# A change to a kernel

A Trainium2 kernel in raw Bass for eight cores. Each change is traced through the code before it is run; then its result is given, and at the end why.

## The inputs

From the reference program:

~~~python
D_MODEL = 1024
BATCH = 16
SEQ = 256
DEPTH = 1
DEC_BATCH = 8
DEC_SEQ = 2048
PAST_LEN = 256
GRID_W = 64
HEAD_DIM = 64
NA_HEADS = 8
NA_ROWS = 8
NA_COLS = 16
SWA_HEADS = 8
SWA_KV_HEADS = 2
SWA_GROUPS = SWA_HEADS // SWA_KV_HEADS
SWA_WINDOW = 128
BLOCK = 128
FFN_DIM = 2816
ROPE_BASE = 10000.0
EPS = 1e-6
NEG_INF = -1e30
N_MOD = 9
NA_WIDTH = NA_HEADS * HEAD_DIM
SWA_Q_WIDTH = SWA_HEADS * HEAD_DIM
SWA_KV_WIDTH = SWA_KV_HEADS * HEAD_DIM
IN_SPLITS = (NA_WIDTH, 2 * NA_WIDTH, 3 * NA_WIDTH,
             3 * NA_WIDTH + SWA_Q_WIDTH,
             3 * NA_WIDTH + SWA_Q_WIDTH + SWA_KV_WIDTH,
             3 * NA_WIDTH + SWA_Q_WIDTH + 2 * SWA_KV_WIDTH)
IN_COLS = IN_SPLITS[-1] + 2 * D_MODEL
def setup_inputs(seed: int = 0) -> dict:
    key = jax.random.key(seed)
    ks = jax.random.split(key, 32)
    nrm = lambda k, shape, s: jax.random.normal(k, shape, jnp.float32) * s
    D, F = D_MODEL, FFN_DIM
    return {
        "x_prompt": nrm(ks[0], (BATCH, SEQ, D), 1.0),
        "x_sample": nrm(ks[1], (DEC_BATCH, DEC_SEQ, D), 1.0),
        "cache_na_k": nrm(ks[2], (DEC_BATCH, DEPTH, PAST_LEN, NA_HEADS, HEAD_DIM), 1.0),
        "cache_na_v": nrm(ks[3], (DEC_BATCH, DEPTH, PAST_LEN, NA_HEADS, HEAD_DIM), 1.0),
        "cache_swa_k": nrm(ks[4], (DEC_BATCH, DEPTH, PAST_LEN, SWA_KV_HEADS, HEAD_DIM), 1.0),
        "cache_swa_v": nrm(ks[5], (DEC_BATCH, DEPTH, PAST_LEN, SWA_KV_HEADS, HEAD_DIM), 1.0),
        "c": nrm(ks[6], (DEC_BATCH, D), 1.0),
        "c_ctx": nrm(ks[7], (D,), 1.0),
        "w_ada": nrm(ks[8], (DEPTH, D, N_MOD * D), 0.5 * D ** -0.5),
        "b_ada": nrm(ks[9], (DEPTH, N_MOD * D), 0.01),
        "norm_ffn1": 1.0 + nrm(ks[10], (DEPTH, D), 0.01),
        "ffn1_w_gate": nrm(ks[11], (DEPTH, D, F), D ** -0.5),
        "ffn1_w_up": nrm(ks[12], (DEPTH, D, F), D ** -0.5),
        "ffn1_w_down": nrm(ks[13], (DEPTH, F, D), F ** -0.5),
        "norm_mix": 1.0 + nrm(ks[14], (DEPTH, D), 0.01),
        "w_in": nrm(ks[15], (DEPTH, D, IN_COLS), D ** -0.5),
        "na_rel_bias": nrm(ks[16], (DEPTH, NA_HEADS, 2 * NA_ROWS - 1, 2 * NA_COLS - 1), 0.1),
        "swa_sink": nrm(ks[17], (DEPTH, SWA_HEADS), 0.5),
        "w_branch_na": nrm(ks[18], (DEPTH, NA_WIDTH, D), NA_WIDTH ** -0.5),
        "w_branch_swa": nrm(ks[19], (DEPTH, SWA_Q_WIDTH, D), SWA_Q_WIDTH ** -0.5),
        "w_out": nrm(ks[20], (DEPTH, D, D), D ** -0.5),
        "norm_ffn2": 1.0 + nrm(ks[21], (DEPTH, D), 0.01),
        "ffn2_w_gate": nrm(ks[22], (DEPTH, D, F), D ** -0.5),
        "ffn2_w_up": nrm(ks[23], (DEPTH, D, F), D ** -0.5),
        "ffn2_w_down": nrm(ks[24], (DEPTH, F, D), F ** -0.5),
        "norm_final": 1.0 + nrm(ks[25], (D,), 0.01),
    }
~~~

## The kernel

This version passes the check below. Parts that the changes do not touch are left out, as marked.

~~~python
import numpy as np
from contextlib import ExitStack
import concourse.bass as bass
import concourse.mybir as mybir
from concourse.bass_utils import run_bass_kernel_spmd
F32 = mybir.dt.float32
BF16 = mybir.dt.bfloat16
AF = mybir.ActivationFunctionType
ALU = mybir.AluOpType
D = 1024
FF = 2816
NCH = 8
NF = 22
T = 2560
TS = 2048
TILE = 512
NT = 5
# ... lines 18 to 49 left out
        self.br, self.c, self.kind, self.t, self.n = br, c, kind, t, n
# ... lines 51 to 53 left out
        self.first = self.final = False
# ... lines 55 to 78 left out
def build():
    nc = bass.Bass("TRN2", target_bir_lowering=False)
    def din(name, shape):
        return nc.dram_tensor(name, shape, F32, kind="ExternalInput").ap()
    def dout(name, shape):
        return nc.dram_tensor(name, shape, F32, kind="ExternalOutput").ap()
    x_fm = din("x_fm", [NT, 128, 4096])
    prm_in = din("prm_in", [128, 120])
    sink_in = din("sink", [8])
    w_ada = din("w_ada", [18, 128, 4096])
    f1w = din("f1w", [NG, 128, 6144])
    f2w = din("f2w", [NG, 128, 6144])
    wv_na = din("wv_na", [128, 4096])
    wqk_na = din("wqk_na", [4, 128, 2048])
    wq_sw = din("wq_sw", [128, 4096])
    wk_sw = din("wk_sw", [128, 2048])
    wv_sw = din("wv_sw", [128, 1024])
    w_mg = din("w_mg", [NCH, 128, 3072])
    w_out = din("w_out", [128, 8192])
# ... lines 98 to 105 stand in the diff
    nk_na = dout("nk_na", [4, 128, 512])
    nv_na = dout("nv_na", [4, 128, 512])
# ... lines 108 to 112 left out
    plan = []
# ... lines 114 to 126 left out
    stores = {}
    for blk in range(16, 20):
# ... lines 129 to 134 left out
    def feed_forward(ph):
        pend = None
        for g in range(NG):
            for t in range(NT):
# ... lines 139 to 141 left out
                for j in range(G):
                    for half in range(2):
                        what = ("gate", "up")[half]
# ... lines 145 to 181 left out
    for t in range(NT):
        if t == 1:
            norm(1, 4)
        for b in range(4):
            proj("vn", 0, 4 * t + b)
            if t == 1:
                plan.append(("nm", 1, 4, range(2 * b, 2 * b + 2)))
# ... lines 189 to 195 stand in the diff
        slots["turn"] += 1
        before, slots[i] = slots[i], user
# ... lines 198 to 200 left out
        b, before = slot(uses)
        for j, key in enumerate(keys):
# ... lines 203 to 207 left out
    for br in range(2):
# ... lines 209 to 213 left out
        for i in range(len(queue) + LOOK):
            if i < len(queue):
# ... lines 216 to 221 left out
                if s.first:
                    units.append(s)
                s.unit = len(units) - 1
# ... lines 225 to 230 stand in the diff
                    if br == 0:
                        fillers([("qn", s.c + 1, s.t), ("kn", s.c + 1, s.t)] if s.c < 3 else [("vs", 0, s.t)])
# ... lines 233 to 238 stand in the diff
            plan.append(("mg", dc, t))
    for t in range(NT):
# ... lines 241 to 254 left out
    with ExitStack() as st:
        def sem(name):
            return st.enter_context(nc.semaphore(name))
        ps_full = [sem(f"ps_full{i}") for i in range(8)]
        ps_free = [sem(f"ps_free{i}") for i in range(8)]
        d_prm, d_sink, d_band = sem("d_prm"), sem("d_sink"), sem("d_band")
        d_x = [sem(f"d_x{i}") for i in range(NT)]
        d_ada = [sem(f"d_ada{i}") for i in range(3)]
        d_ws = [sem(f"d_ws{i}") for i in range(2)]
        d_spill = [sem(f"d_spill{i}") for i in range(NT)]
        d_xt2 = [sem(f"d_xt2_{i}") for i in range(NT)]
        d_wvn, d_wqn, d_wsk, d_wvs = [sem(n) for n in ("d_wvn", "d_wks", "d_wqs", "d_wvs")]
        d_wqk = [sem(f"d_wqk{i}") for i in range(2)]
        d_bias = [sem(f"d_bias{i}") for i in range(2)]
        d_ck, d_cv, d_wo = sem("d_ck"), sem("d_cv"), sem("d_wo")
        d_cs = [sem(f"d_cs{i}") for i in range(2)]
# ... lines 271 to 281 stand in the diff
        ps = st.enter_context(nc.psum_tensor("ps", [128, 8, 512], F32))
        banks = [ps[:, i, :] for i in range(8)]
# ... lines 284 to 286 left out
        def put(name, shape, dt, offset=None):
            size = sizes[dt] * int(np.prod(shape[1:]))
            if offset is None:
                offset = at[0]
                at[0] += -(-size // 32) * 32
            assert offset + size <= 229344, (name, offset + size)
            return nc.alloc_sbuf_tensor_at(name, shape, dt, offset=offset)
        hT = put("hT", [128, NCH, T], BF16)
# ... lines 295 to 305 stand in the diff
        R0 = at[0]
        badaT = prm[:, 0:72]
        gains = prm[:, 72:96].rearrange("p (i c) -> p i c", i=3)
        gfin = prm[:, 96:104]
        condT = prm[:, 104:120].rearrange("p (k c) -> p c k", k=2)
        xT = put("xT", [128, NT, NCH, TILE], F32, R0)
        actb = [put(f"actb{i}", [128, 2, 512], BF16, R0 + 81920 + 2048 * i) for i in range(3)]
        sgb = [put(f"sgb{i}", [128, 512], F32, R0 + 88064 + 2048 * i) for i in range(2)]
        adas = [put(f"adas{i}", [128, 4096], BF16, R0 + 92160 + 8192 * i) for i in range(3)]
# ... lines 315 to 319 left out
        w_g = [put(f"w_g{i}", [128, 3072], BF16, W0 + (18432, 0)[i]) for i in range(2)]
        yT = put("yT", [128, NCH, T], BF16, R0)
# ... lines 322 to 339 stand in the diff
        mT = put("mT", [128, NT, NCH, TILE], BF16, R0 + 49152)
        wo = put("wo", [128, NCH, D], BF16, R0 + 90112)
        def tsl(t):
            return slice(t * TILE, (t + 1) * TILE)
        def kind(t):
# ... lines 345 to 359 left out
        def grid(ap):
            return ap.rearrange("p (r c) -> p r c", c=64)
        def rects(s):
            out, off = [], 0
# ... lines 364 to 369 left out
        def s_banks(s):
            return ps[:, s.slot:s.slot + 2, 0:s.n]
        def p_tile(s):
            return sqb[:, 2 * (s.no % 4):2 * (s.no % 4) + 2, 0:s.n]
# ... lines 374 to 389 stand in the diff
                    e.wait_ge(l_full, s.bias_no + 1)
                else:
                    e.wait_ge(p_full, s.no + 1)
            def fill(u, pairs):
# ... lines 394 to 398 left out
                for i, (out, lhs, rhs) in enumerate(pairs):
                    mm = e.matmul(out, lhs, rhs, start=(i == 0), stop=(i == n - 1))
                mm.then_inc(ps_full[u.b], 1)
            for p in plan:
                what = p[0]
                if what == "ada":
                    piece = p[1]
                    u = u_ada[piece]
                    if piece == 0:
                        e.wait_ge(a_sct, 1)
# ... lines 409 to 413 left out
                    for jj in range(4):
                        for k in range(8):
                            mm = e.matmul(pm[:, jj, :], wv[:, k, jj * 128:(jj + 1) * 128], scT[:, k, :], start=(k == 0),
                                          stop=(k == 7), skip_group_check=True)
                    mm.then_inc(ps_full[u.b], 1)
                elif what == "st":
# ... lines 420 to 426 stand in the diff
                        e.wait_ge(sq_full, (ph * NT + t) * NCH + c + 1)
                        mm = e.matmul(banks[u.b], ones_b[:], sqb[:, c, :], start=(c == 0), stop=(c == 7))
                        mm.then_inc(sq_free if c < 7 else ps_full[u.b], 1)
                elif what in ("gate", "up"):
# ... lines 431 to 438 left out
                    for c in range(NCH):
                        if g == 0 and j == 0 and what == "gate":
                            e.wait_ge(h_done, (ph * NT + t) * NCH + c + 1)
                        mm = e.matmul(banks[u.b], wv[:, c, j * 128:(j + 1) * 128], hT[:, c, tsl(t)], start=(c == 0),
                                      stop=(c == 7))
                    mm.then_inc(ps_full[u.b], 1)
                elif what == "dn":
# ... lines 446 to 454 left out
                    for j in range(G):
                        mm = e.matmul(banks[u.b], wdv[:, j, dc * 128:(dc + 1) * 128], actb[k % 3][:, j, :], start=(j == 0),
                                      stop=(j == G - 1))
                    mm.then_inc(ps_full[u.b], 1)
                elif what == "pj":
# ... lines 460 to 472 left out
                    elif name in ("qn", "kn"):
                        if t == 0:
                            e.wait_ge(d_wqk[i % 2], 16 * (i // 2 + 1))
                        at0 = 0 if name == "qn" else 128
# ... lines 477 to 482 left out
                    else:
# ... lines 484 to 488 left out
                        for b in range(4):
                            k0 = t * TILE + b * 128
                            for k in range(NCH):
                                mm = e.matmul(banks[u.b][:, b * 128:(b + 1) * 128], hT[:, k, k0:k0 + 128], w_vs[:, k, :],
                                              start=(k == 0), stop=(k == 7), skip_group_check=True)
                        mm.then_inc(ps_full[u.b], 1)
                elif what == "S":
# ... lines 496 to 519 left out
                    todo = []
# ... lines 521 to 532 left out
                    else:
                        off = 0
# ... lines 535 to 538 left out
                    for i, (off, n, kk, qq) in enumerate(todo):
                        for hh in range(2):
                            lo = slice(hh * 64, hh * 64 + 64)
                            mm = e.matmul(ps[:, s.slot + hh, off:off + n], kk[lo], qq[lo], start=(i == 0), stop=True,
                                          skip_group_check=True)
                    mm.then_inc(s_full, 1)
                elif what == "PV":
                    s = p[1]
                    if s.first:
# ... lines 548 to 557 stand in the diff
                            e.wait_ge(ps_free[u.b], u.done)
                            e.wait_ge(ps_free[v.b], v.done)
# ... lines 560 to 566 stand in the diff
                    elif s.kind == "pr":
                        for i in range(2):
                            todo.append((i * 256, 256, 16 + 2 * i + s.m, slice(i * 256, (i + 1) * 256)))
# ... lines 570 to 572 left out
                    else:
                        off = 0
                        for mb, n0, n1 in s.parts:
                            n = 128 * (n1 - n0 + 1)
                            todo.append((off, n, mb, slice((n0 - 4 * s.t) * 128, (n1 + 1 - 4 * s.t) * 128)))
# ... lines 578 to 588 stand in the diff
                    w = w_g[dc % 2]
                    wgv = w[:, 0:2048].rearrange("p (k n) -> p k n", k=8)
# ... lines 591 to 593 left out
                    if dc == 0 and t == 0:
                        e.wait_ge(y_done, len(units))
# ... lines 596 to 600 left out
                elif what == "wo":
# ... lines 602 to 605 left out
                    for dc in range(NCH):
                        u = u_wo[t, dc]
                        fill(u, [(banks[u.b], wo[:, k, dc * 128:(dc + 1) * 128], mT[:, t, k, :]) for k in range(NCH)])
        def act(e):
# ... lines 610 to 622 stand in the diff
                what = p[0]
                if what == "sq":
# ... lines 625 to 641 left out
                elif what == "st":
# ... lines 643 to 645 left out
                    if 3 <= n < 18:
                        e.wait_ge(tm_full, (n - 2) * NCH)
                    elif n >= 18:
                        e.wait_ge(fin_norm, (n - 17) * NCH)
                    e.activation(rstd[:, n % 3, :], banks[u.b], AF.Ln, bias=EPS, scale=1.0).then_inc(ps_free[u.b], 1)
                    e.wait_ge(ps_free[u.b], u.done)
                    e.activation(rstd[:, n % 3, :], rstd[:, n % 3, :], AF.Exp, scale=-0.5).then_inc(rs_exp, 1)
                elif what == "nm" and p[1] < 3:
                    ph, t, cs = p[1:]
                    for c in cs:
                        i = (ph * NT + t) * NCH + c
                        e.wait_ge(tm_full, i + 1)
                        e.activation(hT[:, c, tsl(t)], tmpn[:, i % 4, :], AF.Identity,
                                     bias=scal[:, ph, 1, c, kind(t):kind(t) + 1], scale=1.0).then_inc(h_done, 1)
                elif what == "gate":
# ... lines 661 to 668 left out
                    e.activation(sgb[i % 2][:], banks[ug.b], AF.Silu).then_inc(ps_free[ug.b], 1)
                elif what == "pj":
                    name, i, t = key = p[1:]
                    u = u_pj[key]
                    if key in stores:
# ... lines 674 to 681 stand in the diff
                elif what == "S":
                    s = p[1]
                    if s.no >= 4:
                        old = steps[s.no - 4]
                        if old.final:
                            e.wait_ge(o_full, old.unit + 1)
                        else:
                            e.wait_ge(p_free, old.no - old.unit + 1)
                    if s.kind in ("na", "band"):
                        e.wait_ge(l_full, s.bias_no + 1)
                        e.activation(p_tile(s), l_tile(s), AF.Exp).then_inc(p_full, 1)
# ... lines 693 to 713 stand in the diff
                    n = dc * NT + t
                    bg1, bg2, bb1, bb2 = u_mg[dc, t]
                    if n == 0:
                        e.wait_ge(y_done, len(units))
                    if n >= 2:
                        e.wait_ge(m_done, n - 1)
                    for u, i in ((bg1, 0), (bg2, 2)):
                        e.wait_ge(ps_full[u.b], u.full)
                        e.activation(tmpn[:, i + n % 2, :], banks[u.b], AF.Sigmoid).then_inc(ps_free[u.b], 1)
        def dve(e):
            def shift_scale(ph, piece):
# ... lines 725 to 728 left out
                e.tensor_copy(scal[:, ph, 1, :, :], modT[:, 3 * ph * 8:(3 * ph + 1) * 8, :]).then_inc(v_sc, 1)
            def gate(ph, piece):
                u = u_ada[piece]
                e.wait_ge(ps_free[u.b], u.done)
# ... lines 733 to 738 stand in the diff
                if what == "ada":
# ... lines 740 to 743 left out
                    e.tensor_tensor(modT[:, 4 * piece:4 * piece + 4, :], pm,
                                    badaT[:, 4 * piece:4 * piece + 4].unsqueeze(2).to_broadcast([128, 4, 2]),
                                    ALU.add).then_inc(ps_free[u.b], 1)
                    if piece == 3:
                        shift_scale(0, 3)
                        e.wait_ge(v_sc, 1)
                    if piece == 5:
                        gate(0, 5)
                        e.wait_ge(v_sc, 2)
                    if piece == 11:
                        shift_scale(1, 11)
                        gate(1, 11)
                        e.wait_ge(v_sc, 4)
                    if piece == 17:
                        shift_scale(2, 17)
                        gate(2, 17)
                        e.wait_ge(v_sc, 6)
                elif what == "nm":
# ... lines 762 to 765 left out
                    for c in cs:
                        if ph == 3:
                            e.scalar_tensor_tensor(xT[:, t, c, :], xT[:, t, c, :], gfin[:, c:c + 1], rstd[:, n % 3, :], ALU.mult,
                                                   ALU.mult).then_inc(fin_norm, 1)
# ... lines 770 to 775 left out
                elif what == "up":
# ... lines 777 to 786 left out
                    e.tensor_tensor(actb[k % 3][:, j, :], banks[bu.b], sgb[i % 2][:], ALU.mult).then_inc(ps_free[bu.b], 1)
                elif what == "dn":
# ... lines 789 to 797 left out
                    e.scalar_tensor_tensor(xT[:, t, dc, :], banks[u.b], scal[:, ph, 2, dc, kind(t):kind(t) + 1],
                                           xT[:, t, dc, :], ALU.mult, ALU.add).then_inc(ps_free[u.b], 1)
                elif what == "pj":
# ... lines 801 to 804 left out
                    e.wait_ge(ps_full[u.b], u.full)
# ... lines 806 to 818 stand in the diff
                        else:
# ... lines 820 to 829 stand in the diff
                            e.wait_ge(o_full, steps[steps_end[0, 3] - 1].unit + 1)
                        if name == "qs" and i >= 2 and t == 0:
                            e.wait_ge(o_full, steps[steps_end[1, i - 2] - 1].unit + 1)
                        if t == 4:
                            e.tensor_copy(dst, banks[u.b]).then_inc(ps_free[u.b], 1)
# ... lines 835 to 844 left out
                elif what == "S" and p[1].kind in ("na", "band"):
                    s = p[1]
                    k = s.bias_no
                    if s.kind == "band":
                        if s.c == 0 and s.t == 0:
                            e.wait_ge(d_band, 16)
# ... lines 851 to 856 left out
                    if k >= 2:
                        e.wait_ge(p_full, biased[k - 2].no + 1)
                    e.scalar_tensor_tensor(l_tile(s), s_banks(s), 0.125, table, ALU.mult, ALU.add).then_inc(l_full, 1)
                elif what == "PV" and p[1].final:
                    s = p[1]
                    n = s.unit
                    if n == 0:
# ... lines 864 to 873 stand in the diff
                    bg1, bg2, bb1, bb2 = u_mg[dc, t]
# ... lines 875 to 881 stand in the diff
                        e.tensor_tensor(tmpn[:, i + n % 2, :], banks[ub.b], tmpn[:, i + n % 2, :], ALU.mult
# ... lines 883 to 885 left out
                    e.tensor_tensor(mT[:, t, dc, :], tmpn[:, n % 2, :], tmpn[:, 2 + n % 2, :], ALU.add).then_inc(m_done, 1)
                elif what == "wo":
                    t = p[1]
                    e.wait_ge(d_xt2[t], 16)
                    for dc in range(NCH):
                        u = u_wo[t, dc]
                        e.wait_ge(ps_full[u.b], u.full)
                        e.scalar_tensor_tensor(xT[:, t, dc, :], banks[u.b], scal[:, 1, 2, dc, kind(t):kind(t) + 1],
                                               xT[:, t, dc, :], ALU.mult, ALU.add).then_inc(ps_free[u.b], 1)
        def pool(e):
# ... lines 896 to 913 left out
            def bias_load(c):
                e.dma_start(out=bias[c % 2][:].rearrange("p h n -> p (h n)"), in_=bias_in[c]).then_inc(d_bias[c % 2], 16)
# ... lines 916 to 936 left out
            qk_load(0)
# ... lines 938 to 951 stand in the diff
                    e.wait_ge(d_spill[1], 16)
# ... lines 953 to 960 left out
            e.wait_ge(tm_full, 2 * NT * NCH)
            for t in range(NT):
# ... lines 963 to 975 stand in the diff
            e.dma_start(out=w_qs[:].rearrange("p k n -> p (k n)"), in_=wq_sw).then_inc(d_wsk, 16)
            e.dma_start(out=w_ks[:].rearrange("p k n -> p (k n)"), in_=wk_sw).then_inc(d_wqn, 16)
            e.dma_start(out=w_vs[:].rearrange("p k n -> p (k n)"), in_=wv_sw).then_inc(d_wvs, 16)
            u = u_pj["kn", 0, 4]
            e.wait_ge(ps_full[u.b], u.full)
# ... lines 981 to 992 stand in the diff
                            qk_load(3)
                        if s.c < 2:
# ... lines 995 to 1003 stand in the diff
                        mg_load(1)
                    if s.br == 1 and s.t == 4 and s.c == 3:
                        e.dma_start(out=wo[:].rearrange("p k n -> p (k n)"), in_=w_out).then_inc(d_wo, 16)
                elif what == "pj" and p[1] in ("qs", "ks") and p[3] < 4:
                    name, i, t = key = p[1:]
                    u, n = u_pj[key], rope_no[key]
                    dst = qs[i % 2][:, tsl(t)] if name == "qs" else ks[:, i, tsl(t)]
# ... lines 1011 to 1015 left out
                    e.tensor_tensor(dst, ropet[:, 2 * (n % 2), :], ropet[:, 2 * (n % 2) + 1, :], ALU.add).then_inc(r_done, 1)
# ... lines 1017 to 1020 left out
        def sp(e):
            e.dma_start(out=prm[:], in_=prm_in).then_inc(d_prm, 16)
# ... lines 1023 to 1027 left out
            e.wait_ge(d_ws[1], 16)
            x_load(2)
# ... lines 1030 to 1036 stand in the diff
                e.dma_start(out=scrX[t], in_=xT[:, t].rearrange("p c n -> p (c n)")).then_inc(d_spill[t], 16)
            def store(key):
# ... lines 1039 to 1046 stand in the diff
                    src = kvst[n % 2].rearrange("p (b n) -> p b n", n=128)
                else:
                    dst, src = nk_sw[key[1]], kvst[n % 2][0:64, :]
                e.dma_start(out=dst, in_=src).then_inc(d_kv[n % 2], 16)
# ... lines 1051 to 1054 left out
            for c in range(4):
                store(("kn", c, 4))
                if c == 3:
                    e.wait_ge(o_full, steps[steps_end[0, 2] - 1].unit + 1)
# ... lines 1059 to 1073 left out
            for t in range(NT):
                for h in range(2):
                    e.wait_ge(fin_norm, 8 * t + 4 * h + 4)
# ... lines 1077 to 1084 stand in the diff
                pe(e)
            @block.scalar
# ... lines 1087 to 1138 left out
    return np.concatenate(dr, axis=1), np.concatenate(dc, axis=1), np.concatenate(ok, axis=1)
# ... lines 1140 to 1142 left out
def _prep(x_prompt, x_sample, cache_na_k, cache_na_v, cache_swa_k, cache_swa_v, c, c_ctx,
# ... lines 1144 to 1147 left out
    tight = np.ascontiguousarray
# ... lines 1149 to 1153 left out
        return tight(np.concatenate([gate, up, down], axis=2))
# ... lines 1155 to 1166 left out
        mg.append(np.concatenate([rows(gates).reshape(128, 2048), rows(branches, 4).reshape(128, 1024)], axis=1))
# ... lines 1168 to 1171 left out
    shared = {
# ... lines 1173 to 1175 left out
        "wv_na": tight(rows(w[:, 1024:1536]).reshape(128, 4096)), "wqk_na": tight(np.stack([rows(a).reshape(128, 2048) for a in wqk])),
        "wq_sw": tight(rows(w[:, 1536:2048]).reshape(128, 4096)), "wk_sw": tight(rows(wks).reshape(128, 2048)),
        "wv_sw": tight(rows(w[:, 2176:2304]).reshape(128, 1024)), "w_mg": tight(np.stack(mg)),
        "w_out": tight(rows(f(w_out)[0]).reshape(128, 8192)),
        "bias": tight(table.reshape(4, 2, 128, BIAS_N).transpose(0, 2, 1, 3).reshape(4, 128, 2 * BIAS_N)),
        "sink": f(swa_sink)[0],
    }
    shared.update(_consts())
    vectors = [f(b_ada)[0], f(norm_ffn1)[0], f(norm_mix)[0], f(norm_ffn2)[0], f(norm_final)]
    cc, cx = f(c), f(c_ctx)
    cnk, cnv, csk, csv = f(cache_na_k), f(cache_na_v), f(cache_swa_k), f(cache_swa_v)
    in_maps = []
    for i in range(8):
        m = dict(shared)
        x = np.concatenate([x_sample[i], x_prompt[2 * i], x_prompt[2 * i + 1]], axis=0)
        m["x_fm"] = tight(x.reshape(NT, TILE, 8, 128).transpose(0, 3, 2, 1).reshape(NT, 128, 4096))
        m["prm_in"] = tight(np.concatenate(vectors + [cc[i], cx], axis=0).reshape(120, 128).T)
# ... lines 1193 to 1200 stand in the diff
    if "nc" not in _NC_CACHE:
        _NC_CACHE["nc"] = build()
# ... lines 1203 to 1218 left out
~~~

## The check

Each version is built for the chip and then run in the instruction-level simulator with its race detector on. The run must end, and the outputs must be finite and agree with the reference within bounds. A version can fail by a data race, a semaphore race, a deadlock, NaN or inf, wrong values, a read of memory that it has not written, or a refusal by the build. The simulator fills memory that was never written with NaN and refuses most reads of bytes that still belong to an earlier tile. The race detector takes semaphore waits and drains, with what follows from them, as order. Queue order serves between TensorE's matmuls and transposes, except in the row-tile case below; on another engine it does not order a compute instruction's write after an earlier compute instruction's read, whatever the distance. It also counts as data races, when nothing orders them, two engines on one PSUM bank and 32-partition quadrant, reads included; two matmuls from different row tiles of one tiling mode into one bank and quadrant; and two Pool instructions in which different Q7 cores both read or both write the same 16 partitions, the cores being counted from each operand's start partition. A wait on an engine's compute instruction covers its earlier compute instructions. Most reads of SBUF or PSUM bytes last written under another tensor's name are refused, padding included.

## Change 1, to the kernel above

~~~diff
--- before.py
+++ after.py
@@ -98,8 +98,8 @@
     bias_in = din("bias", [4, 128, 2 * BIAS_N])
     ck_na = din("ck_na", [128, 1024])
     ck_sw = din("ck_sw", [128, 512])
-    cv_na = din("cv_na", [128, 2, 512])
-    cv_sw = din("cv_sw", [128, 2, 128])
+    cv_na = din("cv_na", [128, 1024])
+    cv_sw = din("cv_sw", [128, 256])
     c_cs = din("c_cs", [4, 128, 1024])
     c_band = din("c_band", [128, 1536])
     y_fm = dout("y_fm", [NT, 128, 4096])
@@ -189,7 +189,7 @@
         proj("qn", 0, t)
         proj("kn", 0, t)
     before_att = list(B.freed)
-    steps, units, biased, steps_end = [], [], [], {}
+    steps, units, biased, steps_end, ended = [], [], [], {}, []
     slots = {"turn": 0, 0: None, 1: None, 2: None}
     def slot(user):
         i = slots["turn"] % 3
@@ -225,6 +225,8 @@
                 s.slot, s.prev = slot(s)
                 steps_end[br, s.c] = len(steps)
                 plan.append(("S", s))
+                if ended:
+                    plan.append(("div", ended.pop()))
             if i >= LOOK:
                 s = queue[i - LOOK]
                 if s.first:
@@ -233,6 +235,9 @@
                     elif s.c < 3:
                         fillers([("qs", s.c + 1, s.t)])
                 plan.append(("PV", s))
+                if s.final:
+                    ended.append(s)
+        plan.append(("div", ended.pop()))
     for dc in range(NCH):
         for t in range(NT):
             u_mg[dc, t] = [B.ring("mg", range(4)) for _ in range(4)]
@@ -271,11 +276,12 @@
         d_mg = [sem(f"d_mg{i}") for i in range(2)]
         d_kv = [sem(f"d_kv{i}") for i in range(2)]
         d_y = sem("d_y")
-        v_set, v_sc, a_sct, a_es, m_set, m_set2 = [sem(n) for n in ("v_set", "v_sc", "a_sct", "a_es", "m_set", "m_set2")]
+        v_set, v_sc, a_sct, a_es = [sem(n) for n in ("v_set", "v_sc", "a_sct", "a_es")]
+        d_st = [sem(f"d_st{i}") for i in range(4)]
         sq_full, sq_free = sem("sq_full"), sem("sq_free")
         rs_exp, tm_full, h_done, fin_norm = sem("rs_exp"), sem("tm_full"), sem("h_done"), sem("fin_norm")
         s_full, l_full, p_full, p_free = sem("s_full"), sem("l_full"), sem("p_full"), sem("p_free")
-        o_full, o_ln, o_ev, o_rec, y_done = [sem(n) for n in ("o_full", "o_ln", "o_ev", "o_rec", "y_done")]
+        o_full, o_ev, o_ln, o_rec, y_done = [sem(n) for n in ("o_full", "o_ev", "o_ln", "o_rec", "y_done")]
         r_dve, r_mul, r_done = sem("r_dve"), sem("r_mul"), sem("r_done")
         hp_done = sem("hp_done")
         m_done, m_sg = sem("m_done"), sem("m_sg")
@@ -295,11 +301,12 @@
         W0 = at[0]
         wslot = [put(f"wslot{i}", [128, 6144], BF16) for i in range(2)]
         ones_b = put("ones_b", [128, 128], BF16)
+        one64 = put("one64", [128, 64], BF16)
         scal = put("scal", [128, 3, 3, NCH, 2], F32)
         prm = put("prm", [128, 120], F32)
         modT = put("modT", [128, 72, 2], F32)
         scT = put("scT", [128, NCH, 2], BF16)
-        es = put("es", [128, 8], F32)
+        es = put("es", [128, 4], F32)
         sqb = put("sqb", [128, NCH, 512], BF16)
         rstd = put("rstd", [128, 3, 512], F32)
         tmpn = put("tmpn", [128, 4, 512], F32)
@@ -322,18 +329,18 @@
         bias = [put(f"bias{i}", [128, 2, BIAS_N], BF16, R0 + (40960, 25600)[i]) for i in range(2)]
         qn = [put(f"qn{i}", [128, T], BF16, R0 + (81920, 56320)[i]) for i in range(2)]
         kn = [put(f"kn{i}", [128, T], BF16, R0 + (87040, 61440)[i]) for i in range(2)]
-        osb = [put(f"osb{i}", [128, 512], F32, R0 + 66560 + 2048 * i) for i in range(2)]
-        kvst = [rstd[:, 2, :], put("kvst", [128, 512], F32, R0 + 70656)[:]]
+        osb = put("osb", [128, 2, 2, 512], F32, R0 + 66560)
+        kvst = [rstd[:, 2, :], put("kvst", [128, 512], F32, R0 + 74752)[:]]
+        vst = [put(f"vst{i}", [128, 512], F32, R0 + 56320 + 2048 * i) for i in range(4)]
         band = put("band", [128, 3, TILE], BF16, R0 + 110592)
         ropet = put("ropet", [128, 4, 512], F32, R0 + 102400)
         hP = put("hP", [128, 4, NCH, TILE], BF16, R0)
-        vn = put("vn", [128, 16, 768], BF16, R0 + 92160)
-        vnp = put("vnp", [128, 4, 768], BF16, R0 + 72704)
-        cvn = put("cvn", [128, 2, 768], BF16, R0 + 116736)
-        ckn = put("ckn", [128, 4, 256], BF16, R0 + 119808)
-        cks = put("cks", [128, 2, 256], BF16, R0 + 78848)
-        cvs = put("cvs", [128, 2, 384], BF16, R0 + 79872)
-        vs = put("vs", [128, 20, 384], BF16, R0 + 40960)
+        vn = put("vn", [128, 20, 512], BF16, R0 + 92160)
+        cvn = put("cvn", [128, 2, 512], BF16, R0 + 116736)
+        ckn = put("ckn", [128, 4, 256], BF16, R0 + 118784)
+        cks = put("cks", [128, 2, 256], BF16, R0 + 76800)
+        cvs = put("cvs", [128, 2, 128], BF16, R0 + 77824)
+        vs = put("vs", [128, 20, 128], BF16, R0 + 40960)
         csT = put("csT", [128, 2, 2, TILE], F32, R0 + 81920)
         ks = put("ks", [128, 2, T], BF16, R0 + 92160)
         qs = [put(f"qs{i}", [128, T], BF16, R0 + (56320, 61440)[i]) for i in range(2)]
@@ -374,16 +381,10 @@
         def l_tile(s):
             return tmpn[:, 2 * (s.bias_no % 2):2 * (s.bias_no % 2) + 2, 0:s.n]
         def values(s, hh, blk):
-            at0 = 192 * (s.c if s.br == 0 else s.c // 2) + 64 * hh
+            at0 = 128 * s.c + 64 * hh if s.br == 0 else 64 * (s.c // 2)
             if s.kind == "ctx":
-                return (cvn if s.br == 0 else cvs)[:, s.m, at0:at0 + 128]
-            if s.br == 1:
-                return vs[:, blk, at0:at0 + 128]
-            return vn[:, blk, at0:at0 + 128] if blk < 16 else vnp[:, blk - 16, at0:at0 + 128]
-        def two_of(ap, n):
-            return bass.AP(ap.tensor, ap.offset, [list(ap.ap[0]), [192, n], [128, 2], [1, 64]])
-        def ones_of(ap, n):
-            return bass.AP(ap.tensor, ap.offset + 64, [list(ap.ap[0]), [192, n], [1, 64]])
+                return (cvn if s.br == 0 else cvs)[:, s.m, at0:at0 + 64]
+            return (vn if s.br == 0 else vs)[:, blk, at0:at0 + 64]
         def pe(e):
             def step_read(s):
                 if s.kind in ("na", "band"):
@@ -420,7 +421,7 @@
                     ph, t = p[1:]
                     u = u_st[ph, t]
                     if (ph, t) == (0, 0):
-                        e.wait_ge(v_set, 1)
+                        e.wait_ge(v_set, 2)
                     if u.need:
                         e.wait_ge(ps_free[u.b], u.need)
                     for c in range(NCH):
@@ -548,10 +549,9 @@
                         if s.unit == 0:
                             for b in (4, 5):
                                 e.wait_ge(ps_free[b], before_att[b])
-                            e.wait_ge(d_cv, 128)
-                            e.wait_ge(m_set, 24)
+                            e.wait_ge(d_cv, 32)
                         else:
-                            e.wait_ge(o_ev, 2 * s.unit)
+                            e.wait_ge(o_ev, s.unit)
                         if s.br == 0 and s.c == 0:
                             u = u_pj["vn", 0, min(4 * s.t + 7, 15) if s.t < 4 else 19]
                             v = u_pj["vn", 0, min(4 * s.t + 6, 14) if s.t < 4 else 18]
@@ -560,7 +560,6 @@
                         if s.br == 1 and s.c == 0 and s.t == 0:
                             u = u_pj["vs", 0, 4]
                             e.wait_ge(ps_free[u.b], u.done)
-                            e.wait_ge(m_set2, 20)
                     todo = []
                     if s.kind == "ctx":
                         todo.append((0, TILE, None, slice(None)))
@@ -578,11 +577,13 @@
                             off += n
                     e.wait_ge(p_full, s.no + 1)
                     for i, (off, n, blk, where) in enumerate(todo):
-                        for hh in range(2):
-                            o = banks[4 + hh]
-                            out = grid(o)[:, where[0], where[1]] if s.kind == "na" else o[:, where]
-                            mm = e.matmul(out, values(s, hh, blk), p_tile(s)[:, hh, off:off + n],
-                                          start=s.first and i == 0, stop=s.final and i == len(todo) - 1, skip_group_check=True)
+                        for b in (4, 5):
+                            for hh in range(2):
+                                o = banks[b][64 * hh:64 * hh + 64, :]
+                                out = grid(o)[:, where[0], where[1]] if s.kind == "na" else o[:, where]
+                                mm = e.matmul(out, values(s, hh, blk) if b == 4 else one64[:], p_tile(s)[:, hh, off:off + n],
+                                              start=s.first and i == 0, stop=s.final and i == len(todo) - 1,
+                                              skip_group_check=True)
                     mm.then_inc(o_full if s.final else p_free, 1)
                 elif what == "mg":
                     dc, t = p[1:]
@@ -610,13 +611,19 @@
             def store(key):
                 u, n = u_pj[key], stores[key]
                 e.wait_ge(ps_full[u.b], u.full)
-                if n == 0:
-                    e.wait_ge(d_spill[4], 16)
-                    e.wait_ge(tm_full, 2 * NT * NCH)
-                if n >= 2:
-                    e.wait_ge(d_kv[n % 2], 16 * (n // 2))
                 lo = slice(0, 64) if key[0] == "ks" else slice(0, 128)
-                e.copy(kvst[n % 2][lo, :], banks[u.b][lo, :]).then_inc(ps_free[u.b], 1)
+                if n < 4:
+                    if n == 0:
+                        for t in (3, 4):
+                            e.wait_ge(d_spill[t], 16)
+                    buf = vst[n]
+                else:
+                    if n == 4:
+                        e.wait_ge(tm_full, 2 * NT * NCH)
+                    if n >= 6:
+                        e.wait_ge(d_kv[n % 2], 16 * ((n - 4) // 2))
+                    buf = kvst[n % 2]
+                e.copy(buf[lo, :], banks[u.b][lo, :]).then_inc(ps_free[u.b], 1)
             e.wait_ge(d_prm, 16)
             e.activation(scT[:], condT, AF.Silu).then_inc(a_sct, 1)
             for p in plan:
@@ -674,8 +681,7 @@
                         store(key)
                     elif name == "vn" and t % 2 == 1:
                         e.wait_ge(ps_full[u.b], u.full)
-                        e.copy(two_of(vn[:, t, :], 4), banks[u.b].rearrange("p (c j n) -> p c j n", c=4, j=2)
-                               ).then_inc(ps_free[u.b], 1)
+                        e.copy(vn[:, t, :], banks[u.b]).then_inc(ps_free[u.b], 1)
                     elif name == "qn" and i == 0:
                         e.wait_ge(ps_full[u.b], u.full)
                         e.copy(qn[0][:, tsl(t)], banks[u.b]).then_inc(ps_free[u.b], 1)
@@ -693,21 +699,19 @@
                     else:
                         e.wait_ge(s_full, s.no + 1)
                         e.activation(p_tile(s), s_banks(s), AF.Exp, scale=0.125).then_inc(p_full, 1)
-                elif what == "PV" and p[1].final:
+                elif what == "div":
                     s = p[1]
                     n = s.unit
                     if n == 0:
-                        e.wait_ge(d_sink, 16)
+                        e.wait_ge(d_sink, 32)
                         e.activation(es[:], es[:], AF.Exp).then_inc(a_es, 1)
                         e.wait_ge(a_es, 1)
                     if n >= 2:
                         e.wait_ge(y_done, n - 1)
-                    e.wait_ge(o_full, n + 1)
-                    for hh in range(2):
-                        lo, hi = slice(hh * 64, hh * 64 + 64), slice(64 - hh * 64, 128 - hh * 64)
-                        add = 0.0 if s.br == 0 else es[hi, 2 * s.c + hh:2 * s.c + hh + 1]
-                        e.activation(rstd[lo, n % 2, :], banks[4 + hh][hi, :], AF.Ln, bias=add, scale=1.0).then_inc(o_ln, 1)
-                    e.wait_ge(o_ln, 2 * n + 2)
+                    e.wait_ge(o_ev, n + 1)
+                    add = 0.0 if s.br == 0 else es[:, s.c:s.c + 1]
+                    e.activation(rstd[:, n % 2, :], osb[:, n % 2, 1, :], AF.Ln, bias=add, scale=1.0).then_inc(o_ln, 1)
+                    e.wait_ge(o_ln, n + 1)
                     e.activation(rstd[:, n % 2, :], rstd[:, n % 2, :], AF.Exp, scale=-1.0).then_inc(o_rec, 1)
                 elif what == "mg":
                     dc, t = p[1:]
@@ -733,6 +737,7 @@
                 e.tensor_scalar(scal[:, ph, 2, :, :], modT[:, (3 * ph + 2) * 8:(3 * ph + 3) * 8, :],
                                 0.5 if ph != 1 else 1.0, None, ALU.mult).then_inc(v_sc, 1)
             e.memset(ones_b[:], 1.0 / D).then_inc(v_set, 1)
+            e.memset(one64[:], 1.0).then_inc(v_set, 1)
             e.wait_ge(d_prm, 16)
             for p in plan:
                 what = p[0]
@@ -806,13 +811,14 @@
                     if key in stores:
                         e.wait_ge(ps_free[u.b], u.done - 1)
                     if name == "vn":
-                        dst = vn[:, t, :] if t < 16 else vnp[:, t - 16, :]
-                        e.tensor_copy(two_of(dst, 4), banks[u.b].rearrange("p (c j n) -> p c j n", c=4, j=2)
-                                      ).then_inc(ps_free[u.b], 1)
+                        e.tensor_copy(vn[:, t, :], banks[u.b]).then_inc(ps_free[u.b], 1)
                     elif name in ("qn", "kn"):
                         if i >= 2 and t == 0:
                             old = steps[steps_end[0, i - 2] - 1]
                             e.wait_ge(o_full, old.unit + 1)
+                        if i == 1 and t == 0:
+                            for d in d_st:
+                                e.wait_ge(d, 16)
                         dst = (qn if name == "qn" else kn)[i % 2][:, tsl(t)]
                         if name == "qn" or t == 4:
                             e.tensor_copy(dst, banks[u.b]).then_inc(ps_free[u.b], 1)
@@ -820,10 +826,8 @@
                             e.tensor_copy(dst.rearrange("p (b r c) -> p r b c", b=4, r=8),
                                           banks[u.b].rearrange("p (r b c) -> p r b c", r=8, b=4)).then_inc(ps_free[u.b], 1)
                     elif name == "vs":
-                        src = banks[u.b].rearrange("p (b k n) -> p b k n", b=4, k=2)
-                        dst = vs[:, 4 * t:4 * t + 4, :].rearrange("p b (k n) -> p b k n", k=2)
-                        e.tensor_copy(dst[:, :, :, 0:64], src)
-                        e.tensor_copy(dst[:, :, :, 128:192], src).then_inc(ps_free[u.b], 1)
+                        e.tensor_copy(vs[:, 4 * t:4 * t + 4, :].rearrange("p b n -> p (b n)"), banks[u.b]
+                                      ).then_inc(ps_free[u.b], 1)
                     else:
                         dst = qs[i % 2][:, tsl(t)] if name == "qs" else ks[:, i, tsl(t)]
                         if (name, i, t) == ("ks", 0, 0):
@@ -864,10 +868,8 @@
                         e.wait_ge(d_spill[4], 16)
                     if n >= 2:
                         e.wait_ge(y_done, n - 1)
-                    for hh in range(2):
-                        lo = slice(hh * 64, hh * 64 + 64)
-                        e.wait_ge(o_ln, 2 * n + hh + 1)
-                        e.tensor_copy(osb[n % 2][lo, :], banks[4 + hh][lo, :]).then_inc(o_ev, 1)
+                    e.wait_ge(o_full, n + 1)
+                    e.tensor_copy(osb[:, n % 2], ps[:, 4:6, :]).then_inc(o_ev, 1)
                 elif what == "mg":
                     dc, t = p[1:]
                     n = dc * NT + t
@@ -875,7 +877,7 @@
                     if n == 0:
                         e.wait_ge(y_done, len(units))
                         for i in range(2):
-                            e.wait_ge(d_kv[i], 16 * ((len(stores) + 1 - i) // 2))
+                            e.wait_ge(d_kv[i], 16 * ((len(stores) - 3 - i) // 2))
                     for ug, ub, i in ((bg1, bb1, 0), (bg2, bb2, 2)):
                         e.wait_ge(ps_free[ug.b], ug.done)
                         e.wait_ge(ps_full[ub.b], ub.full)
@@ -938,14 +940,7 @@
             u = u_ada[17]
             e.wait_ge(ps_full[u.b], u.full)
             e.dma_start(out=ckn[:].rearrange("p c n -> p (c n)"), in_=ck_na).then_inc(d_ck, 16)
-            for m in range(2):
-                for j in range(2):
-                    e.dma_start(out=cvn[:, m, :].rearrange("p (c n) -> p c n", c=4)[:, :, 128 * j:128 * j + 64],
-                                in_=cv_na[:, m, :].rearrange("p (c n) -> p c n", c=4)[:, :, 64 * j:64 * j + 64]
-                                ).then_inc(d_cv, 16)
-                e.memset(ones_of(cvn[:, m, :], 4), 1.0).then_inc(m_set, 1)
-            for blk in range(16):
-                e.memset(ones_of(vn[:, blk, :], 4), 1.0).then_inc(m_set, 1)
+            e.dma_start(out=cvn[:].rearrange("p m n -> p (m n)"), in_=cv_na).then_inc(d_cv, 16)
             for t in range(4):
                 if t == 0:
                     e.wait_ge(d_spill[0], 16)
@@ -963,13 +958,7 @@
                 e.wait_ge(d_spill[t], 16)
             bias_load(0)
             e.dma_start(out=cks[:].rearrange("p c n -> p (c n)"), in_=ck_sw).then_inc(d_ck, 16)
-            for m in range(2):
-                for j in range(2):
-                    e.dma_start(out=cvs[:, m, :].rearrange("p (k n) -> p k n", k=2)[:, :, 128 * j:128 * j + 64],
-                                in_=cv_sw[:, m, :].rearrange("p (k n) -> p k n", k=2)).then_inc(d_cv, 16)
-                e.memset(ones_of(cvs[:, m, :], 2), 1.0).then_inc(m_set, 1)
-            for blk in range(4):
-                e.memset(ones_of(vnp[:, blk, :], 4), 1.0).then_inc(m_set, 1)
+            e.dma_start(out=cvs[:].rearrange("p m n -> p (m n)"), in_=cv_sw).then_inc(d_cv, 16)
             u = u_pj["vn", 0, 19]
             e.wait_ge(ps_full[u.b], u.full)
             bias_load(1)
@@ -981,12 +970,12 @@
             qk_load(2)
             for p in plan:
                 what = p[0]
-                if what == "PV" and p[1].final:
+                if what == "div":
                     s = p[1]
                     n = s.unit
                     e.wait_ge(o_rec, n + 1)
-                    e.wait_ge(o_ev, 2 * n + 2)
-                    e.tensor_tensor(yT[:, 4 * s.br + s.c, tsl(s.t)], osb[n % 2][:], rstd[:, n % 2, :], ALU.mult
+                    e.wait_ge(o_ev, n + 1)
+                    e.tensor_tensor(yT[:, 4 * s.br + s.c, tsl(s.t)], osb[:, n % 2, 0, :], rstd[:, n % 2, :], ALU.mult
                                     ).then_inc(y_done, 1)
                     if s.br == 0 and s.t == 4:
                         if s.c == 0:
@@ -995,9 +984,6 @@
                             bias_load(s.c + 2)
                         if s.c == 1:
                             mg_load(0)
-                        if s.c == 2:
-                            for blk in range(20):
-                                e.memset(ones_of(vs[:, blk, :], 2), 1.0).then_inc(m_set2, 1)
                         if s.c == 3:
                             e.dma_start(out=band[:].rearrange("p m n -> p (m n)"), in_=c_band).then_inc(d_band, 16)
                     if s.br == 1 and s.t == 4 and s.c == 2:
@@ -1030,7 +1016,8 @@
             e.wait_ge(d_ws[0], 16)
             x_load(3)
             x_load(4)
-            e.dma_start(out=es[:], in_=bass.AP(sink_in.tensor, 0, [[0, 128], [1, 8]])).then_inc(d_sink, 16)
+            for hh in range(2):
+                e.dma_start(out=es[64 * hh:64 * hh + 64, :], in_=bass.AP(sink_in.tensor, hh, [[0, 64], [2, 4]])).then_inc(d_sink, 16)
             for t in range(NT):
                 u = dn[0, NG - 1, t, 7]
                 e.wait_ge(ps_free[u.b], u.done)
@@ -1039,8 +1026,9 @@
                 u, n = u_pj[key], stores[key]
                 e.wait_ge(ps_free[u.b], u.done)
                 if key[0] == "vn":
-                    dst, src = nv_na[key[2] - 16], kvst[n % 2]
-                elif key[0] == "kn":
+                    e.dma_start(out=nv_na[n], in_=vst[n][:]).then_inc(d_st[n], 16)
+                    return
+                if key[0] == "kn":
                     dst, src = nk_na[key[1]], kvst[n % 2]
                 elif key[0] == "vs":
                     dst = nv_sw.rearrange("(b p) n -> p b n", p=128)
@@ -1077,8 +1065,10 @@
                     e.dma_start(out=y_fm[t, :, h * 2048:(h + 1) * 2048],
                                 in_=xT[:, t, 4 * h:4 * h + 4].rearrange("p c n -> p (c n)")).then_inc(d_y, 16)
             e.wait_ge(d_y, 16 * 2 * NT)
+            for d in d_st:
+                e.wait_ge(d, 16)
             for i in range(2):
-                e.wait_ge(d_kv[i], 16 * ((len(stores) + 1 - i) // 2))
+                e.wait_ge(d_kv[i], 16 * ((len(stores) - 3 - i) // 2))
         with nc.Block() as block:
             @block.tensor
             def _(e):
@@ -1193,8 +1183,8 @@
         m["ck_na"] = tight(cnk[i, 0].reshape(256, 4, 128).transpose(2, 1, 0).reshape(128, 1024))
         ckb = csk[i, 0].transpose(2, 1, 0).reshape(64, 512)
         m["ck_sw"] = tight(np.concatenate([ckb, ckb], axis=0))
-        m["cv_na"] = tight(cnv[i, 0].reshape(2, 128, 512).transpose(1, 0, 2))
-        m["cv_sw"] = tight(csv[i, 0].reshape(2, 128, 128).transpose(1, 0, 2))
+        m["cv_na"] = tight(cnv[i, 0].reshape(2, 128, 512).transpose(1, 0, 2).reshape(128, 1024))
+        m["cv_sw"] = tight(csv[i, 0].reshape(2, 128, 128).transpose(1, 0, 2).reshape(128, 256))
         in_maps.append(m)
     return in_maps
 def _run(in_maps):
~~~

### Trace

1. The diff in order.
- `cv_na`, `cv_sw` become flat 2-D inputs.
- A list `ended` and a new plan entry `("div", s)` appear, appended after a later `S` and once after each branch's loop.
- `m_set`, `m_set2` go; `d_st[0..3]` come.
- `one64` is added, `es` shrinks to [128, 4].
- `osb` becomes one [128, 2, 2, 512] tensor; `kvst[1]` moves; `vst` is new; `vn`, `cvn`, `ckn`, `cks`, `cvs`, `vs` lose their ones columns.
- `values` returns 64 columns; `v_set` is awaited at 2; `d_cv` at 32; `o_ev` at `s.unit`.
- PV issues four matmuls per piece, into banks 4 and 5, halves 0 and 64.
- ACT `store` is rewritten; the division moves from PV to `div` and reads `osb`.
- DVE copies both banks in one `tensor_copy`; Pool multiplies at `div`.
- SP splits the sink load and stores `vst`; the `d_kv` totals drop by four stores.
- The host reshapes the caches.

2. PV matmuls. The output is `banks[b][64 * hh:64 * hh + 64, :]`, the stationary operand is 64 columns over 128 rows, and the moving one is `p_tile(s)[:, hh, ...]`. Both halves use one full row tile and differ only in column tile. Does one half's `start` clear the other's partial sums? The Trainium skill's PSUM page says that `first_mm` clears a bank only over the quadrants written: 0-1 for hh=0, 2-3 for hh=1. The four starts at i=0 therefore touch four separate regions. For `pr`, columns 256-511 at i=1 find clear bits and overwrite. The accumulation holds.

3. Values. Branch 0 uses column 128c+64hh. Branch 1 uses 64*(c//2); heads 2c and 2c+1 belong to KV head c//2, and `vs` has 128 columns. The denominator in bank 5 comes from `one64`, memset to 1.0 before the second `v_set` increment and awaited by PE at (0,0). The numbers agree.

4. Sink. For hh, partitions 64hh..64hh+63 get sink elements hh, hh+2, hh+4, hh+6, so column c holds head 2c+hh. Two DMAs add 32, and ACT waits for 32. The sum is added before `Ln`. This closes.

5. PSUM hand-over. DVE waits `o_full >= n+1`, copies banks 4:6 and adds one `o_ev`. PE's unit n waits `o_ev >= n`; unit 1 needs 1, unit 39 needs 39. Only DVE reads the two banks now, so no second reader collides. `osb[:, n % 2]` is reused after `y_done >= n-1`, which means units 0..n-2 in order. Both ACT and Pool have read by then, since Pool follows `o_rec`. Closed, provided the divisions run in unit order.

6. Space, offsets from R0. `vst` is 56320..64512, inside xT tile 3 (49152..65536). ACT waits `d_spill[3]` and `[4]` first. Could norm still read that tile? Earlier ACT `nm` entries wait on `tm_full`, and PE's projection follows the hidden states; the exact placement of norm (1,3) is left out, while (1,4) is in tile 1's projections. `qn1` and `kn1` cover 56320..66560; DVE waits all four `d_st` before either's first tile at i=1. `osb` is 66560..74752, `kvst[1]` 74752..76800, `cks` up to 77824, `cvs` up to 78336: disjoint.

7. `vn` is 92160..112640; `band` at 110592 covers blocks 18 and 19. Its load follows the division of branch 0, c=3, t=4, hence the last `o_full` of that branch. `ks` and the rope buffer are guarded at `("ks", 0, 0)` by `o_full` of the same final unit. `vs` (40960..46080) lies over `bias[0]`; PE's earlier PV waits on `p_full`, and ACT's on `l_full`, put the c=2 reads before `ps_full` of the `vs` projection. Closed.

8. Store counts. n=0..3 are `vn` 16..19, matching `nv_na[n]`. n=6 waits 16*1 on `d_kv[0]` after n=4. The total for i=0 is (len-3)//2, the even stores from 4 on. The counts fit. `cvn` and `cvs` are one DMA each, 32 in all.

9. Order of `div`. Per trip: S(i), then at most one `ended.pop()`, then PV(i-LOOK), then `ended.append` if final. After the loop, one `ended.pop()`. Can two units wait in `ended`? The trips i >= len(queue) add PVs but no S, so they pop nothing. The last unit is evidently t=4, since Pool does its per-c loads after it. Its `pr` steps cover both prompts at once, blocks `16 + 2 * i + s.m`, so m takes 0 and 1: two steps.

10. With len = L, the preceding unit (c=3, t=3) ends at queue index L-3. Its PV is at trip L-3+LOOK.
- LOOK=1: trip L-2, and the S of trip L-1 brings its division. Then only the last unit remains. Sound.
- LOOK=2: trip L-1, after that trip's pop. Trips L and L+1 have no S, so `ended` is [unit 18, unit 19], and the single pop takes 19.
- LOOK=3: trip L, same result.
The value of `LOOK` stands in lines left out. Three S slots and four probability tiles (`s.no % 4`) fit 2 or 3 and also permit 1.

11. Follow LOOK=2. ACT meets div(19): `y_done >= 18` holds from units 0..17, and `o_ev >= 20` is reached. It does one `Ln`, making `o_ln` 19, then executes `e.wait_ge(o_ln, n + 1)`, which needs 20. The missing increment belongs to div(18), later on the same ACT queue, after the next branch's first S. ACT stops for ever. In branch 1 the unit left behind would never be divided at all, so `y_done` could not reach `len(units)`.

12. Weighing. Data flow, semaphores and overlaps close where printed. The one exposed place is the single pop at the tail; it stalls on every schedule if the look-ahead is at least two, and is harmless at one. A constant named for looking ahead, with three slots and four tiles, more likely exceeds one. The forecast is a deadlock, held with real doubt because the constant is unseen.

Verdict before the run: it deadlocks (chance of passing: 40 in 100).

### Result

The version was refused by the build.

~~~text
ValueError: Your last dimension for sink ap.ap=[[0, 64], [2, 4]] isn't contiguous! This results in O(n) DMAs for 1 element each. Fix or silence with `dma_start(..., allow_slow_non_contiguous=True)` or `with nc.allow_non_contiguous_dma(reason=...)`, which add [1, 1] padding
  line 1192, in _run: _NC_CACHE["nc"] = build()
  line 1085, in build: @block.sync
  line 1087, in _: sp(e)
  line 1020, in sp: e.dma_start(out=es[64 * hh:64 * hh + 64, :], in_=bass.AP(sink_in.tensor, hh, [[0, 64], [2, 4]])).then_inc(d_sink, 16)
~~~

## Trying a fix

The refused sink pattern is `[[0, 64], [2, 4]]`: partition step 0 over 64 partitions, then four elements two apart. It comes from change 1's `bass.AP(sink_in.tensor, hh, [[0, 64], [2, 4]])`, which replaced a load with last step 1. The sink stays in head order on the host, so column c on half hh needs element 2c+hh, and the last dimension has step 2. Each float becomes a transfer of its own, which the build refuses. A repair can give each half four neighbouring elements while `es[64*hh.., c]` still holds head 2c+hh. The host can supply this: `reshape(4, 2).T` flattened is heads 0,2,4,6,1,3,5,7, so half hh starts at 4*hh with step 1. That removes the stride instead of allowing it. The other changed loads, `cv_na`, `cv_sw` and the `vst` store, are contiguous.

~~~diff
--- before.py
+++ after.py
@@ -1018,5 +1018,5 @@
             x_load(4)
             for hh in range(2):
-                e.dma_start(out=es[64 * hh:64 * hh + 64, :], in_=bass.AP(sink_in.tensor, hh, [[0, 64], [2, 4]])).then_inc(d_sink, 16)
+                e.dma_start(out=es[64 * hh:64 * hh + 64, :], in_=bass.AP(sink_in.tensor, 4 * hh, [[0, 64], [1, 4]])).then_inc(d_sink, 16)
             for t in range(NT):
                 u = dn[0, NG - 1, t, 7]
@@ -1169,5 +1169,5 @@
         "w_out": tight(rows(f(w_out)[0]).reshape(128, 8192)),
         "bias": tight(table.reshape(4, 2, 128, BIAS_N).transpose(0, 2, 1, 3).reshape(4, 128, 2 * BIAS_N)),
-        "sink": f(swa_sink)[0],
+        "sink": tight(f(swa_sink)[0].reshape(4, 2).T).reshape(8),
     }
     shared.update(_consts())
~~~

Both sink loads now end in step 1 and stay within the eight elements, two DMAs still add 32 to `d_sink`, and each column still holds head 2c+hh. No space or count changes. The refusal may have hidden the fault feared in steps 9 to 11: if `LOOK` is at least two, the single tail `ended.pop()` leaves a unit undivided and the run deadlocks. That constant is unseen, so the outcome is close to even. Chance of passing: 52 in 100.

The patched version deadlocked.

~~~text
DeadlockException: Deadlock detected!
simulate(): machine quiescent with 5 timeline(s) still parked — deadlock:
  Core 0: ACT waits for an instruction of its own.
  Core 0: ACT is stuck at I-14153 (EventSemaphore, just before kernel.py:715): o_ln (Sem177) is 19 and must be >= 20. ACT I-14166 (Activation, kernel.py:713) would add 1, but comes 13 instructions after this wait, on the same engine; 19 more instructions would add to it.
  Core 0: PL is stuck at I-20447 (EventSemaphore, just before kernel.py:978): o_rec (Sem178) is 18 and must be >= 20. ACT I-14154 (Activation, kernel.py:715) would add 1, but comes 1 instruction after I-14153, where ACT is stuck; 20 more instructions would add to it.
[cut]
~~~

### A second try, on top of the first

The first try's cause was right: the stride refusal is gone, and the deadlock it hid, foreseen in steps 9 to 11, now shows. `o_ln` is 19, its wait needs 20. ACT lines 713 and 715 belong to unit 19's division: 18 units divided, then one `Ln`, make 19. Pool also asks `o_rec` for 20, and it is 18. So division 19 stands before division 18. The tail trips append PVs without an S, so nothing pops unit 18, and the one `ended.pop()` after the loop takes the newest entry. Likely `LOOK` is at least two. Branch 1 ends by the same line. The message is cut after the Pool entry. A repair must issue every pending division, oldest first, before the next branch; draining at that line serves both branches and leaves the in-loop placement alone.

~~~diff
--- before.py
+++ after.py
@@ -238,5 +238,6 @@
                 if s.final:
                     ended.append(s)
-        plan.append(("div", ended.pop()))
+        while ended:
+            plan.append(("div", ended.pop(0)))
     for dc in range(NCH):
         for t in range(NT):
~~~

Divisions 18, 19 and likewise 38, 39 now come in unit order, so `o_ln`, `o_rec` and `y_done` advance by one each. DVE's copy of unit 19 needs `y_done >= 18`, which units 0 to 17 supply before the tail, and PE's unit 19 needs only the copy of unit 18. Inside the loop at most one unit is pending. The remaining risk is a race or a stale byte in the reused regions, above all `vst` and `vs`, whose guards rest partly on unseen lines. Chance of passing: 80 in 100.

The patched version passed the check.

The pass confirms both causes: the patch cures the unit-step refusal and the order of divisions, and gives up none of the change. No race appeared; it was not run on a chip. Try 2's guess that `LOOK` is at least two fits the deadlock. Two slips: the `Ln` "13 instructions after this wait" belongs to a later division, not unit 19's; and "at most one unit is pending" fails in the tail trips, where two are.

## Why change 1 failed

The rule that refuses the build is the message's own: in this raw Bass kernel, the last dimension of a DMA's access pattern must be contiguous, unless the code explicitly allows a non-contiguous one. The Trainium skill's DMA page gives the cost behind it: a strided last dimension lowers to one descriptor per element. Before the change one load brought all eight sinks to every partition, and the head was picked afterwards by a column of `es`.

The fault behind it has a different rule. `o_ln` and `o_rec` are counts that name a unit only if the divisions stand in the plan in unit order, because ACT waits for `n + 1` and cannot pass its own wait to reach an older unit's division. Before the change the division sat in the `PV` entry of the same unit, so the plan kept that order by itself. A list that is filled by `PV` entries and emptied after `S` entries has to be emptied completely, oldest first, after the branch's last `PV` entry and before the next branch's divisions.

On a chip. The build refuses this version, so no program exists and nothing reaches a chip.

The trace in hindsight. Step 4 went wrong. It visited the right lines and worked out the elements ("hh, hh+2, hh+4, hh+6") and the count of 32, then closed. It assumed that a DMA with the right addresses is an operand the builder takes. The step 2 in `[2, 4]`, set beside the removed `[1, 8]`, showed a strided last dimension, and the DMA page warns of that form. Step 12's "one exposed place" is therefore false, and its forecast of a deadlock missed the first result: the build stopped before anything ran.

Steps 9 to 11 hold. Once the sink loads were mended, the run stopped at the wait that step 11 names. That also settles what step 10 left open: a look-ahead of one would have left no second unit behind.

Step 1 misreads the diff for `ckn` and `cks`: their shapes are unchanged and only their offsets move, so they lose no ones columns. This bears on neither fault.

To carry over. When a change writes or rewrites a DMA's access pattern, check that the last dimension is contiguous or that a non-contiguous one is explicitly allowed, apart from checking that the addresses and the semaphore count are right.
